# A change to a kernel

A Trainium2 kernel in Tile. Each change is traced through the code before it is run; then its result is given, and at the end why.

## The inputs

From the reference program:

~~~python
D_MODEL = 1024
BATCH = 1
SEQ = 1024
DEPTH = 2
DEC_BATCH = 8
DEC_SEQ = 4
PAST_LEN = 8192
PAGE_SIZE = 128
N_MIXERS = 2
GLA_HEADS = 4
GLA_DK = D_MODEL // 2
GLA_DV = D_MODEL
GLA_DK_HEAD = GLA_DK // GLA_HEADS
GLA_DV_HEAD = GLA_DV // GLA_HEADS
GLA_GATE_RANK = 16
GLA_TAU = 16.0
GLA_CHUNK = 64
GLA_IN = 2 * GLA_DK + 2 * GLA_DV + GLA_GATE_RANK
CONV_WIDTH = 3
D_FF = 4 * D_MODEL
N_GLA = (DEPTH + 1) // 2
N_CONV = DEPTH // 2
ALPHA = (2 * DEPTH) ** 0.25
BETA = (8 * DEPTH) ** -0.25
LN_EPS = 1e-5
RMS_EPS = 1e-6
kernel_name = "gla_shortconv_hybrid_step"
_drawn_inputs = setup_inputs
def setup_inputs(seed: int = 0) -> dict:
    key = jax.random.key(seed)
    ks = jax.random.split(key, 20)
    nrm = jax.random.normal
    f32 = jnp.float32
    return {
        "x_prompt": nrm(ks[0], (BATCH, SEQ, D_MODEL), f32),
        "x_sample": nrm(ks[1], (DEC_BATCH, DEC_SEQ, D_MODEL), f32),
        "state_gla": 0.5 * nrm(ks[2], (N_GLA, DEC_BATCH, GLA_HEADS, GLA_DK_HEAD, GLA_DV_HEAD), f32),
        "state_conv": nrm(ks[3], (N_CONV, DEC_BATCH, CONV_WIDTH - 1, D_MODEL), f32),
        "gla_w_in": nrm(ks[4], (N_GLA, D_MODEL, GLA_IN), f32) * D_MODEL ** -0.5,
        "gla_w_gate_up": nrm(ks[5], (N_GLA, GLA_GATE_RANK, GLA_DK), f32) * GLA_GATE_RANK ** -0.5,
        "gla_b_gate": 0.1 * nrm(ks[6], (N_GLA, GLA_DK), f32),
        "gla_norm_g": 1.0 + 0.01 * nrm(ks[7], (N_GLA, GLA_HEADS, GLA_DV_HEAD), f32),
        "gla_w_o": nrm(ks[8], (N_GLA, GLA_DV, D_MODEL), f32) * (GLA_DV ** -0.5 * BETA),
        "conv_w_in": nrm(ks[9], (N_CONV, D_MODEL, 3 * D_MODEL), f32) * D_MODEL ** -0.5,
        "conv_w_conv": nrm(ks[10], (N_CONV, CONV_WIDTH, D_MODEL), f32) * CONV_WIDTH ** -0.5,
        "conv_w_out": nrm(ks[11], (N_CONV, D_MODEL, D_MODEL), f32) * (D_MODEL ** -0.5 * BETA),
        "mlp_w_up": nrm(ks[12], (DEPTH, D_MODEL, D_FF), f32) * D_MODEL ** -0.5,
        "mlp_w_down": nrm(ks[13], (DEPTH, D_FF, D_MODEL), f32) * (D_FF ** -0.5 * BETA),
        "ln1_g": 1.0 + 0.01 * nrm(ks[14], (DEPTH, D_MODEL), f32),
        "ln1_b": 0.01 * nrm(ks[15], (DEPTH, D_MODEL), f32),
        "ln2_g": 1.0 + 0.01 * nrm(ks[16], (DEPTH, D_MODEL), f32),
        "ln2_b": 0.01 * nrm(ks[17], (DEPTH, D_MODEL), f32),
    }
def setup_inputs(seed=0):
    import zlib
    import numpy as np
    out = dict(_drawn_inputs(seed))
    spreads = {}
    factors = {'gla_norm_g': 25.161, 'ln1_g': 3.602, 'ln1_b': 3.472, 'ln2_g': 3.824, 'ln2_b': 10.027}
    for name, (base, spread) in spreads.items():
        noise = np.random.default_rng([zlib.crc32(name.encode()), seed]).standard_normal(out[name].shape)
        drawn = base * np.exp(spread * noise) if base else spread * noise
        out[name] = __import__('jax').numpy.asarray(drawn.astype(out[name].dtype))
    for name, factor in factors.items():
        out[name] = (out[name] * factor).astype(out[name].dtype)
    return out
~~~

## The kernel

This version passes the check below. Parts that the changes do not touch are left out, as marked.

~~~python
import math
from contextlib import ExitStack
import concourse.bass as bass
import concourse.tile as tile
from concourse import mybir
from concourse.masks import make_identity
from concourse._compat import with_exitstack
F32 = mybir.dt.float32
F32R = mybir.dt.float32r
U8 = mybir.dt.uint8
AF = mybir.ActivationFunctionType
ALU = mybir.AluOpType
PSUM = bass.MemoryType.PSUM
P = 128
D = 1024
KC = D // P
# ... lines 17 to 20 left out
NTOK = SEQ + NS
TGS = [(0, 384), (384, 384), (768, 288)]
TT = [(t * P, P) for t in range(8)] + [(SEQ, NS)]
H = 4
DK = 128
DV = 256
# ... lines 27 to 29 left out
DFF = 4096
ALPHA = 4 ** 0.25
LN_EPS = 1e-5
RMS_EPS = 1e-6
RINGW = 384
NRING = 8
KB = 1
PE_GHZ = 2.24
WARM = 8
D_VAR, D_RSTD, D_FIN = 6000, 500, 1000
NW = 4
# ... lines 41 to 46 stand in the diff
UP = (1, 2, 5, 6, 3, 7, 4)
DOWN = (7, 1, 6, 4, 2, 5, 3)
def f32(ap):
    return ap.bitcast(F32)
@with_exitstack
def hybrid_step(ctx, tc, x_prompt, x_sample, state_gla, state_conv, gla_w_in, gla_w_gate_up, gla_b_gate,
                gla_norm_g, gla_w_o, conv_w_in, conv_w_conv, conv_w_out, mlp_w_up, mlp_w_down,
                ln1_g, ln1_b, ln2_g, ln2_b,
                y_prompt, y_sample, gla_p, gla_s, conv_p, conv_s):
    nc = tc.nc
    V, A, G, PE = nc.vector, nc.scalar, nc.gpsimd, nc.tensor
    count = [0]
    const = ctx.enter_context(tc.tile_pool(name="const", bufs=1))
# ... lines 60 to 66 stand in the diff
    small = glac.enter_context(tc.tile_pool(name="small", bufs=2))
    def nm(s):
        count[0] += 1
        return f"{s}{count[0]}"
    def ps():
        return psp.tile([P, 512], F32, tag="ps", name=nm("ps"))
    def ring():
        return ringp.tile([P, RINGW], F32, tag="ring", name=nm("ring"))
    def raw():
        return rawp.tile([P, D], F32, tag="raw", name=nm("raw"))
    identity = const.tile([P, 144], F32, name="identity")
    ident = identity[:, :P]
    cbuf = const.tile([P, 384], F32, name="cbuf")
    make_identity(nc, ident)
    eps = const.tile([P, 2], F32, name="eps")
    epst = {e: eps[:, i:i + 1] for i, e in enumerate((LN_EPS, RMS_EPS))}
# ... lines 83 to 88 left out
    XH = [gx.tile([P, KC, n], F32R, name=f"XH{i}") for i, (_, n) in enumerate(TGS)]
    XL = [gx.tile([P, KC, n], F32R, name=f"XL{i}") for i, (_, n) in enumerate(TGS)]
    xs = gx.tile([P, KC, NS], F32, name="xs")
    zflat = zp.tile([P, KC * NTOK], F32, name="Z")
    Z = zflat.rearrange("p (k n) -> p k n", n=NTOK)
    ACC = [Z[:, :, t0:t0 + n] for t0, n in TGS]
    gconst = glac.enter_context(tc.tile_pool(name="gconst", bufs=1))
# ... lines 96 to 109 left out
    V.tensor_tensor(mask_sf.rearrange("p (s l) -> p s l", l=LSEQ),
                    mask_f[:NS, :NS].rearrange("p (s l) -> p s l", l=LSEQ),
                    blk.unsqueeze(2).to_broadcast([NS, NSEQ, LSEQ]), op=ALU.mult)
# ... lines 113 to 139 left out
    def add(src, shape, centered=False):
        units.append((src, shape, centered))
    for h in range(H):
        for base in (0, 512):
            add(wi[:, :, base + h * DK:base + (h + 1) * DK], [KC, P])
        for half in range(2):
            add(wi[:, half * 4:half * 4 + 4, 1024 + h * DV:1024 + (h + 1) * DV], [4, DV])
        for m in range(2):
            c0 = 2048 + h * DV + m * P
            add(wi[:, :, c0:c0 + P], [KC, P])
        for m in range(2):
            r0 = h * DV + m * P
            add(gla_w_o[0, r0:r0 + P, :], [KC, P], True)
# ... lines 153 to 155 left out
    def issue():
        if issued[0] >= len(units):
            return
        src, shape, centered = units[issued[0]]
        r = raw()
        rv = r.rearrange("p (a b) -> p a b", b=shape[1])
        if len(src.shape) == 2:
            src = src.rearrange("p (a b) -> p a b", b=shape[1])
        nc.sync.dma_start(rv, src)
        if shape == [4, DV]:
            raw_v.append(rv)
        hi = wp.tile([P, D], F32R, tag="whi", name=nm("whi"))
        lo = wp.tile([P, D], F32R, tag="wlo", name=nm("wlo"))
        if centered:
            mean = small.tile([P, 1], F32, tag="wmean", name=nm("wmean"))
            A.activation(hi, r, AF.Identity, accum_out=mean)
            V.tensor_scalar(mean, mean, -1.0 / D, None, op0=ALU.mult)
            A.activation(hi, r, AF.Identity, bias=mean)
            V.scalar_tensor_tensor(lo, r, mean, f32(hi), op0=ALU.add, op1=ALU.subtract)
        else:
            A.copy(hi, r)
            V.tensor_sub(lo, r, f32(hi))
        issued[0] += 1
        ready.append((hi.rearrange("p (a b) -> p a b", b=shape[1]), lo.rearrange("p (a b) -> p a b", b=shape[1])))
    def take():
        return ready.pop(0)
    clock = [0.0]
    later = []
    def cost(n, passes):
        clock[0] += passes * (n / PE_GHZ + 3.0)
    def after(key, *steps):
        later.append([clock[0] + steps[0][0], key, list(steps)])
    def run_one(chain):
        chain[2].pop(0)[1]()
        if chain[2]:
            chain[0] = clock[0] + chain[2][0][0]
        else:
            later.remove(chain)
    def tick():
        for chain in list(later):
            while chain[2] and chain[0] <= clock[0]:
                run_one(chain)
    def need(key):
        for chain in list(later):
            while chain[1] == key and chain[2]:
                run_one(chain)
    def mm(out, w, x, start=True, stop=True):
        PE.matmul(out, w, x, start=start, stop=stop)
        cost(out.shape[-1], 4)
    def mm3(out, wh, wl, xh, xl, first, last):
        PE.matmul(out, wh, xh, start=first, stop=False)
        PE.matmul(out, wh, xl, start=False, stop=False)
        PE.matmul(out, wl, xh, start=False, stop=last)
        cost(out.shape[-1], 3)
    def proj(unit, tg):
        wh, wl = unit
        n = TGS[tg][1]
        need(("x", tg))
        acc = ps()
        for k in range(KC):
            mm3(acc[:, :n], wh[:, k, :], wl[:, k, :], XH[tg][:, k, :], XL[tg][:, k, :], k == 0, k == KC - 1)
        tick()
        return acc
    def accumulate(us, hs, tg, first=False, last=None):
        n = TGS[tg][1]
        z = ACC[tg]
        while last is not None and tg in waiting:
            need(("centered", waiting[0]))
        sums = [None, None]
        nl = normed(tg) if last is not None else 0
        for m in range(KC):
# ... lines 227 to 234 stand in the diff
                V.tensor_add(z[:, m, :], z[:, m, :], acc[:, :n])
            if nl:
                sq = ring()
                A.activation(sq[:, :nl], z[:, m, :nl], AF.Square)
                e = 0 if m in (5, 7) else 1
                if sums[e] is None:
                    sums[e] = sq
                else:
                    (V, G)[e].tensor_add(sums[e][:, :nl], sums[e][:, :nl], sq[:, :nl])
            tick()
        if nl:
            layer_norm(tg, sums, *last)
    def normed(tg):
        return max(0, min(TGS[tg][1], TH - TGS[tg][0]))
    table = [None]
    def explog():
        if table[0] != "explog":
            tc.keep_in_program_order(A.preload_act_table_set("natural_log_exp_and_others"))
            table[0] = "explog"
    def rstd_of(var_ps, n, eps, scale=1.0, out=None):
        y = ring()
        explog()
        A.activation(y[:, :n], var_ps[:, :n], AF.Ln, scale=scale, bias=epst[eps])
        v = ring()
        V.tensor_scalar(v[:, :n], var_ps[:, :n], scale, eps, op0=ALU.mult, op1=ALU.add)
        A.activation(y[:, :n], y[:, :n], AF.Exp, scale=-0.5)
        t = ring()
        V.tensor_mul(t[:, :n], y[:, :n], y[:, :n])
        V.scalar_tensor_tensor(t[:, :n], t[:, :n], -0.5, v[:, :n], op0=ALU.mult, op1=ALU.mult)
        out = y if out is None else out
        V.scalar_tensor_tensor(out[:, :n], t[:, :n], 1.5, y[:, :n], op0=ALU.add, op1=ALU.mult)
        return out
    def mean_over(src, n):
        hi = ringp.tile([P, RINGW], F32R, tag="ring", name=nm("ring"))
        lo = ringp.tile([P, RINGW], F32R, tag="ring", name=nm("ring"))
        V.tensor_copy(hi[:, :n], src[:, :n])
        V.tensor_sub(lo[:, :n], src[:, :n], f32(hi[:, :n]))
        def product():
            out = ps()
            PE.matmul(out[:, :n], ones_r, hi[:, :n], start=True, stop=False)
            PE.matmul(out[:, :n], ones_r, lo[:, :n], start=False, stop=True)
            cost(n, 2)
            return out
        return product
    def layer_norm(tg, sums, pg, pb):
        n = normed(tg)
        z = ACC[tg][:, :, :n]
        box = {}
        def split():
            V.tensor_add(sums[0][:, :n], sums[0][:, :n], sums[1][:, :n])
            box["mean"] = mean_over(sums[0], n)
        def var():
# ... lines 287 to 303 stand in the diff
        if len(waiting) == 1:
            center_next()
    def center_next():
        tg = waiting[0]
        n = TGS[tg][1]
        z = ACC[tg]
        box = {}
        def total():
            need(("x", tg))
            s = box["s"] = cbuf
            G.tensor_add(s[:, :n], z[:, 0, :], z[:, 1, :])
            for k in range(2, KC):
                G.tensor_add(s[:, :n], s[:, :n], z[:, k, :])
        def split():
            box["mean"] = mean_over(box["s"], n)
        def mean():
            box["mu"] = box["mean"]()
        def less(k):
            pair = z[:, k:k + 2, :]
            V.tensor_tensor(pair, pair, box["mu"][:, :n].unsqueeze(1).to_broadcast([P, 2, n]), op=ALU.subtract)
        def done():
            waiting.pop(0)
            if waiting:
                center_next()
        after(("centered", tg), (1000, total), (9000, split), (1500, mean), (500, lambda: less(0)),
              *[(1000, lambda k=k: less(k)) for k in range(2, KC, 2)], (0, done))
    staged = []
    def load_x(t):
# ... lines 332 to 335 left out
        else:
            xr = raw()
            nc.sync.dma_start(xr[:tn, :], x_sample.rearrange("s l d -> (s l) d"))
        staged.append(xr)
    def transpose_x(t):
        t0, tn = TT[t]
        tg, off = t // 3, (t % 3) * P
        for kk in range(0, KC, 4):
            pt = ps().rearrange("p (k t) -> p k t", t=P)
            for k in range(4):
                PE.transpose(pt[:, k, :tn], staged[t][:tn, (kk + k) * P:(kk + k + 1) * P], ident[:tn, :tn])
            hi = XH[tg][:, kk:kk + 4, off:off + tn]
            A.copy(hi, pt[:, :, :tn])
            V.tensor_sub(XL[tg][:, kk:kk + 4, off:off + tn], pt[:, :, :tn], f32(hi))
    start = ctx.enter_context(ExitStack())
    start.enter_context(tc.manual_schedule(engines={mybir.EngineType.PE, mybir.EngineType.Activation,
                                                    mybir.EngineType.DVE}))
    wgl = ring()[:, :KC * RANK].rearrange("p (k r) -> p k r", r=RANK)
    idle = ps()
    for _ in range(WARM):
        PE.matmul(idle[:, :P], ones_d, ones_d, start=True, stop=True)
# ... lines 357 to 368 left out
    pqk = [proj(uqk[0], 0)]
    for t in range(3, 6):
        transpose_x(t)
    wg2 = ringp.tile([P, RINGW], F32R, tag="ring", name="wg2")[:, :KC * 2 * RANK].rearrange("p (k r) -> p k r", k=KC)
    V.tensor_copy(wg2[:, :, 0:RANK], wgl)
    V.tensor_sub(wg2[:, :, RANK:], wgl, f32(wg2[:, :, 0:RANK]))
    pqk.append(proj(uqk[1], 0))
    for t in range(6, 9):
        transpose_x(t)
    par_rows = raw()
# ... lines 379 to 385 left out
    col = {}
# ... lines 387 to 392 left out
        col[name] = row
        row += r
    par = const.tile([P, row], F32, name="par")
# ... lines 396 to 399 left out
    with tc.tile_pool(name="gp", bufs=3) as gp:
        def gt(tag, shape, bufs=3, dt=F32):
# ... lines 402 to 404 left out
        def low_rank(tg):
            n = TGS[tg][1]
            pg = ps()
# ... lines 408 to 412 left out
            V.tensor_sub(gl[tg][32:64, :], pg[:32, :n], f32(gl[tg][0:32, :]))
            A.copy(gl[tg][64:96, :], f32(gl[tg][0:32, :]))
        def gate(h, tg):
            n = TGS[tg][1]
            zp = ps()
            PE.matmul(zp[:, :n], w_gate[:, h * DK:(h + 1) * DK], gl[tg], start=True, stop=True)
            cost(n, 1)
            bias = par[:, col["b_gate"] + h:col["b_gate"] + h + 1]
            a = ring()
            explog()
            A.activation(a[:, :n], zp[:, :n], AF.Abs, bias=bias)
            mn = ring()
            V.tensor_scalar(mn[:, :n], zp[:, :n], bias, 0.0, op0=ALU.add, op1=ALU.min)
            A.activation(a[:, :n], a[:, :n], AF.Exp, scale=-1.0)
            A.activation(a[:, :n], a[:, :n], AF.Ln, bias=1.0)
            V.tensor_sub(mn[:, :n], mn[:, :n], a[:, :n])
            b = gt("b", [P, 384])
            for s0, s1, c in segments(tg):
                r0 = 0 if c == CH else 384
                V.tensor_tensor_scan(b[:, s0:s1], reset[:, r0:r0 + s1 - s0], mn[:, s0:s1], 0.0, op0=ALU.mult,
                                     op1=ALU.add)
            return b
        def queries_keys(h, tg, b, uq, uk, dec):
            n = TGS[tg][1]
            pq = pqk.pop(0) if pqk else proj(uq, tg)
            eb = ring()
            explog()
            A.activation(eb[:, :n], b[:, :n], AF.Exp, scale=1.0 / TAU)
            enb = ring()
            A.activation(enb[:, :n], b[:, :n], AF.Exp, scale=-1.0 / TAU)
            ekl = ring()
            last = gt("last", [P, 6], 2)
            d0 = tg * 6
            for s0, s1, c in segments(tg):
# ... lines 447 to 451 left out
                if c == CH:
                    ends = last[:, 0:nch]
                    V.tensor_copy(ends, b3[:, :, c - 1])
                    e2 = ends.rearrange("p (t c) -> p t c", c=2)
                    V.tensor_tensor(e2[:, :, 0], e2[:, :, 0], e2[:, :, 1], op=ALU.add)
                V.tensor_tensor(ekl[:, s0:s1].rearrange("p (c t) -> p c t", t=c),
                                ends.unsqueeze(2).to_broadcast([P, nch, c]), b3, op=ALU.subtract)
            A.activation(ekl[:, :n], ekl[:, :n], AF.Exp, scale=1.0 / TAU)
            q_ = gt("g", [P, 384], 9)
            V.scalar_tensor_tensor(q_[:, :n], pq[:, :n], DK ** -0.5, eb[:, :n], op0=ALU.mult, op1=ALU.mult)
            pk = pqk.pop(0) if pqk else proj(uk, tg)
# ... lines 463 to 472 left out
            V.tensor_tensor(qx[:, :nt * P].rearrange("p (c t) -> p c t", t=CH),
                            q_[:, :nt * P].rearrange("p (c t) -> p c t", t=CH),
                            fac[:, :2 * nt].unsqueeze(2).to_broadcast([P, 2 * nt, CH]), op=ALU.mult)
            return q_, k_, kk_, qx
        def rms(h, tg, o):
            n = TGS[tg][1]
# ... lines 479 to 482 left out
                A.activation(box["b"][:, :n], o[:, 1, :n], AF.Square)
                (V if tg == 2 else G).tensor_add(box["a"][:, :n], box["a"][:, :n], box["b"][:, :n])
            def split():
                box["mean"] = mean_over(box["a"], n)
            def var():
                box["var"] = box["mean"]()
            def norm():
                rstd = rstd_of(box["var"], n, RMS_EPS, D // DV)
                for m in range(2):
                    ncol = col["norm_g"] + h * 2 + m
# ... lines 493 to 501 stand in the diff
            sr = ring()
            A.activation(sr[:, :n], pr[:, :n], AF.Silu)
# ... lines 504 to 510 stand in the diff
        def core(h, qkk, uv, dec, o):
            state = {"S": None}
            dec2 = gt("dec2", [P, 8], 2)
            d3 = dec[:, 0:16].rearrange("p (t c) -> p t c", c=2)
            V.tensor_tensor(dec2, d3[:, :, 0], d3[:, :, 1], op=ALU.mult)
            def early(t):
                tg, off, tn = t // 3, (t % 3) * P, TT[t][1]
                sl = slice(off, off + tn)
                q_, k_, kk_, qx = qkk[tg]
                pk2 = ps()
                if t < 8:
                    PE.transpose(pk2[:, :P], kk_[:, sl], ident)
# ... lines 523 to 525 left out
                else:
                    kk4 = ring()[:, :P]
                    V.tensor_copy(kk4.rearrange("p (g t) -> p g t", g=4),
                                  kk_[:, sl].unsqueeze(1).to_broadcast([P, 4, NS]))
                    PE.transpose(pk2[:, :P], kk4, ident)
                    k2t = ring()[:, :2 * P]
                    for j in range(2):
                        V.tensor_scalar(k2t[:, j * P:(j + 1) * P], pk2[:, :P], seq[:, j:j + 1], None, op0=ALU.mult)
                psc = ps()
                mm(psc[:tn, :tn], k_[:, sl], q_[:, sl])
                if t < 8:
                    st = sT[t % 2]
                    V.copy_predicated(st, mask_p, psc[:, :P])
                    px = ps()
                    mm(px[:, :CH], k_[:, sl], qx[:, off + CH:off + P])
                    A.copy(st[0:CH, CH:P], px[:CH, :CH])
# ... lines 542 to 545 left out
            def sample_values():
                pv = ps()
                for half in range(2):
                    w = raw_v.pop(0)
                    for g in range(4):
                        PE.matmul(pv[g * NS:(g + 1) * NS, :DV], xs[:, half * 4 + g, :], w[:, g, :], start=half == 0,
                                  stop=half == 1)
                cost(DV, 8)
                v4 = gt("v4", [P, DV], 1)
                A.copy(v4, pv[:, :DV])
                return v4
            def values(t):
                tg, off, tn = t // 3, (t % 3) * P, TT[t][1]
                sl = slice(off, off + tn)
                pv = ps()
                if t == 8:
                    mm(pv[:NS, :DV], rep4, v4)
                else:
                    for k in range(KC):
                        wh, wl = uv[k // 4]
                        mm3(pv[:tn, :DV], XH[tg][:, k, sl], XL[tg][:, k, sl], wh[:, k % 4, :], wl[:, k % 4, :], k == 0,
                            k == KC - 1)
                vt = gt("vt", [P, DV], 2)
                if t == 8:
                    for g in range(4):
                        (V.tensor_copy, A.copy)[g % 2](vt[g * NS:(g + 1) * NS, :], pv[:NS, :DV])
                else:
                    A.copy(vt[:tn, :], pv[:tn, :DV])
                tick()
                return vt
            def chunks(t, k2t, st, vt):
                tg, off = t // 3, (t % 3) * P
                qx = qkk[tg][3]
                pkv = ps()
# ... lines 580 to 584 left out
                po = [ps(), ps()]
                for m in range(2):
                    mm(po[m][:, :P], vt[:, m * P:(m + 1) * P], st, stop=S is None)
                    if S is not None:
# ... lines 589 to 597 left out
            def sample(k2t, st, vt):
# ... lines 599 to 612 left out
                def outputs():
                    x = box.pop()
                    po = ps()
                    for m in range(2):
                        ms = slice(m * P, (m + 1) * P)
# ... lines 618 to 621 left out
                    after(("states",), (STEP, products), *[(STEP, lambda j=j: state(j)) for j in range(2)])
                def products():
                    box.extend(ps() for _ in range(4))
# ... lines 625 to 628 left out
                def state(j):
                    for g in range(4):
                        S = s0[j][:, g, :]
                        V.scalar_tensor_tensor(S, S, dec[:, 16 + 4 * j + g:17 + 4 * j + g],
                                               box[g][:, j * DV:(j + 1) * DV], op0=ALU.mult, op1=ALU.add)
                    nc.gpsimd.dma_start(gla_s[0, 4 * j:4 * j + 4, h].rearrange("s p v -> p s v"), s0[j])
                after(("sample",), (0, inter), (2000, outputs))
# ... lines 636 to 641 left out
            for t in range(9):
                if t == 5:
                    for half in range(2):
                        s0.append(raw().rearrange("p (s v) -> p s v", v=DV))
# ... lines 646 to 662 left out
        for tg in range(3):
            low_rank(tg)
        bs = [gate(0, tg) for tg in range(2)]
        start.close()
        held = None
        edge = ctx.enter_context(ExitStack())
        for h in range(H):
# ... lines 670 to 672 left out
            for tg in range(3):
                qkk.append(queries_keys(h, tg, bs[tg], uq, uk, dec))
                if tg == 0 and held is not None:
                    held()
                if (h, tg) == (0, 1):
                    bs.append(gate(0, 2))
            if h == 0:
# ... lines 680 to 682 left out
                for tg, (t0, n) in enumerate(TGS):
                    for k in range(KC):
                        G.tensor_add(ACC[tg][:, k, :], f32(XH[tg][:, k, :]), f32(XL[tg][:, k, :]))
# ... lines 686 to 691 left out
            ur = [take(), take()]
            uo = [take(), take()]
            last = h == H - 1
            hs = []
            def out(tg, hs=hs, uo=uo, h=h, last=last):
                accumulate(uo, hs[tg], tg, first=h == 0, last=(col["ln1g"], col["ln1b"]) if last else None)
                if tg == 2:
                    issue()
                    issue()
            for tg in range(3):
# ... lines 702 to 707 stand in the diff
                    issue()
                if not last:
                    if tg > 0:
                        out(tg - 1)
# ... lines 712 to 730 stand in the diff
    z2 = work.tile([P, KC * NTOK], F32, name="Z2")
    Z2 = z2.rearrange("p (k n) -> p k n", n=NTOK)
    SB = work.tile([P, NB, 512], F32, name="SB")
    cst = cbuf[:, 0:KC * 16].rearrange("p (j s) -> p j s", s=16)
    cnew = cbuf[:, KC * 16:KC * 34].rearrange("p (j s) -> p j s", s=18)
    HQ = {}
    def quads(p_, *qs):
        for q in qs:
            HQ[q] = [p_.tile([P, TH], F32, name=nm(f"H{q}_")) for s in range(NB)]
    quads(hp, 11, 22)
    quads(htop, 21, 12)
# ... lines 742 to 757 stand in the diff
        w = src.shape[-1]
        A.copy(hi[:, :w], src)
        V.tensor_sub(lo[:, :w], src, f32(hi[:, :w]))
        return hi, lo
    def load(queue, dst, src, **kw):
        if len(src.shape) == 3:
            dst = dst.rearrange("p (a b) -> p a b", b=src.shape[2])
        queue.dma_start(dst, src, **kw)
    def tq(t, i, j, k):
        return t[:, i * 4 + k, j * TH:(j + 1) * TH]
    def product(out, wh, wl, bh, bl, first, last, tiles=(0, 1), at=0, nt=NT, parts=(0, 1, 2)):
        for i, (w, b) in ((i, ((wh, bh), (wh, bl), (wl, bh))[i]) for i in parts):
            for n in tiles:
                c = at + n * 512
                PE.matmul(out[:, c:c + nt], w, b[:, n * nt:(n + 1) * nt], start=first and i == 0,
                          stop=last and i == parts[-1])
                cost(nt, 1)
    class Unit:
        def __init__(self, quad, plan, slot, *where, own=None):
            kind, self.blocks, self.leads = plan
            self.quad, self.slot, self.where = quad, slot, where or ("w", 3)
            self.sums = kind != "raw"
# ... lines 780 to 784 left out
            self.issued, self.parts, self.dst = 0, None, own
        def ready(self):
            return self.behind is None or self.behind.parts is not None
        def issue(self):
            i, b = self.issued, self.blocks[self.issued]
            self.issued += 1
            if self.dst is None:
                self.dst = SB[:, self.slot, :] if self.sums else wt()
            if b == "SB":
                self.reads.issue_all()
            src = SB[:, self.slot, :] if b == "SB" else self.quad(b)
            if i == 0 and self.fresh:
                load(nc.sync, self.dst, src)
            else:
                load(nc.gpsimd, self.dst, src, accum_op=ALU.add)
        def issue_all(self):
            while self.issued < len(self.blocks):
                self.issue()
        def split(self):
            self.issue_all()
# ... lines 805 to 810 stand in the diff
        s, v, y, t = (room[:, i, :] for i in range(4))
        box = {}
        def square(k):
            if k == 0:
                V.memset(t[:, 0:P], 1.0 / D)
                A.activation(s, z[:, 0, :], AF.Square)
            else:
                sq = tt()
                A.activation(sq, z[:, k, :], AF.Square)
                V.tensor_add(s, s, sq)
        def var():
            pv = box["var"] = ps2()
            for n in range(2):
                mm(pv[:, n * 512:n * 512 + NT], t[:, 0:P], s[:, n * NT:(n + 1) * NT])
        def rstd_():
            p = cols(box["var"])
            V.tensor_scalar(two(v), p, LN_EPS, None, op0=ALU.add)
            A.activation(two(y), p, AF.Ln, bias=epst[LN_EPS])
            A.activation(y, y, AF.Exp, scale=-0.5)
            V.tensor_mul(t, y, y)
            V.scalar_tensor_tensor(t, t, -0.5, v, op0=ALU.mult, op1=ALU.mult)
            V.scalar_tensor_tensor(y, t, 1.5, y, op0=ALU.add, op1=ALU.mult)
        def finish(zk, k, *rs):
            for c, r in rs:
                V.tensor_mul(zk[:, c], zk[:, c], r)
            g, b = (par[:, col[c] + k:col[c] + k + 1] for c in ("ln1g", "ln1b"))
            if k % 2:
                A.activation(zk, zk, AF.Identity, scale=g, bias=b)
            else:
                V.tensor_scalar(zk, zk, g, b, op0=ALU.mult, op1=ALU.add)
        def first(k):
            finish(Z[:, k, 0:TH], k, (slice(0, 384), cbuf), (slice(384, TH), identity))
            if k == KC - 1:
                make_identity(nc, ident)
        def second(k):
            finish(z[:, k, :], k, (slice(0, TH), y))
        after(("x", 1), *[(100, lambda k=k: first(k)) for k in range(4, KC)])
        after(("x", 2), (3000, lambda: square(0)), *[(100 * (k % 2), lambda k=k: square(k)) for k in range(1, KC)],
              (100, var), (100, rstd_),
              *[(100 * (k not in (3, 5)), lambda k=k: second(k)) for k in range(KC)])
    in_sb = {}
    ONE, TWO, SUM, ON1, ON2 = (11000,), (15000, 9000), (21000, 14000), (12000,), (17000, 9000)
    WUP = {1: ("raw", (11,), ONE), 2: ("raw", (12,), ONE), 5: ("sum", (21, 22), SUM), 6: ("on", (11,), ON1),
           3: ("on", (12,), ON1), 7: ("sum", (11, 21), SUM), 4: ("raw", (22,), ONE)}
    WDOWN = {7: ("raw", (11, 21), TWO), 1: ("raw", (11,), ONE), 6: ("raw", (11, "SB"), TWO), 4: ("raw", (22,), ONE),
             2: ("raw", (12,), ONE), 5: ("on", (), ()), 3: ("on", (11, 12), ON2)}
    EARLY = ("sum", (21, 22), SUM)
    OWN = ("raw", ("SB", 11, 12), (64000, 54000, 48000))
    steps = []
    def step(prep, work_, done, n=0, units=()):
        steps.append((prep, work_, done, n * 122, units))
    def hook(fn):
        step(None, None, fn)
    def up(x, pairs, relu):
        def blocks(prod, box):
            if prod == 1:
                return [split(tq(x, 0, 0, k), TH, "b", 5) for k in range(4)]
            if prod == 2:
                return [split(tq(x, 1, 0, k), TH, "b", 5) for k in range(4)]
            if prod == 3:
                return [split(tq(x, 1, 1, k), TH, "b", 5) for k in range(4)]
            out = []
            for k in range(4):
# ... lines 874 to 888 left out
                out.append(split(t, TH, "b", 5))
            return out
        def done(prod, s, acc):
            h11, h12, h21, h22 = (two(HQ[q][s]) for q in (11, 12, 21, 22))
            p = cols(acc)
            def final(h, sign):
                if relu:
                    A.activation(h, h, AF.Relu, scale=sign)
                    A.activation(h, h, AF.Square)
            if prod == 1:
                A.copy(h11, p)
                A.copy(h21, p)
            elif prod == 2:
                V.tensor_add(h11, h11, p)
                final(h11, 1.0)
            elif prod == 5:
                A.copy(h12, p)
                A.copy(h22, p)
            elif prod == 6:
                V.tensor_sub(h21, h21, p)
                V.tensor_add(h12, h12, h21)
            elif prod == 3:
                V.tensor_add(h12, h12, p)
                final(h12, 1.0)
            elif prod == 7:
                V.tensor_add(h21, h21, p)
                V.tensor_add(h22, h22, h21)
                final(h22, -1.0)
            else:
                V.tensor_add(h21, h21, p)
                if relu:
                    V.scalar_tensor_tensor(h21, h21, 0.0, h21, op0=ALU.min, op1=ALU.mult)
        box = {}
        for prod in UP:
            for i, (s, quad) in enumerate(pairs):
# ... lines 924 to 931 stand in the diff
                            need(("x", 1))
                        if prod == 5:
                            need(("ln", 1))
                            need(("x", 2))
                        box["b"] = blocks(prod, box)
                    b2["b"] = box["b"]
                def work_(b2=b2, early=(prod, i) == (1, 0)):
                    acc = b2["acc"] = ps2()
                    wh, wl = b2["w"]
                    for parts in ((0,), (2,), (1,)) if early else ((0, 1, 2),):
                        for k in range(4):
                            bh, bl = b2["b"][k]
                            product(acc, wh[:, k * P:(k + 1) * P], wl[:, k * P:(k + 1) * P], bh, bl, k == 0,
                                    k == 3 and 1 in parts, parts=parts)
                step(prep, work_, lambda prod=prod, s=s, b2=b2: done(prod, s, b2["acc"]), 24, (u,))
            if prod in hooks:
                hook(hooks.pop(prod))
    hooks = {}
    def down(z, pairs, last, final=False):
        def block(prod, s, part=slice(0, TH)):
            h11, h12, h21, h22 = (HQ[q][s] for q in (11, 12, 21, 22))
            src = {7: h12, 1: h11, 6: h11, 4: h12, 2: h21, 5: h11, 3: h22}[prod]
            if prod == 7:
                V.tensor_sub(h12, h22, h12)
            elif prod == 6:
                V.tensor_add(h11, h11, h12)
            elif prod == 4:
                V.tensor_sub(h12, h11, h21)
            out = split(src[:, part], TH, "b", 5)
# ... lines 961 to 963 left out
        def done(prod, m, acc):
# ... lines 965 to 973 left out
            elif prod == 1:
                A.copy(r, p)
                V.tensor_add(z11, z11, p)
            elif prod == 6:
# ... lines 978 to 981 left out
            elif prod == 4:
                V.tensor_sub(z21, z21, p)
            elif prod == 2:
                V.tensor_add(z11, z11, p)
            elif prod == 5:
# ... lines 987 to 990 left out
        parts = ((0, LAST), (LAST, TH)) if final else ((0, NT), (NT, TH))
        def done_part(prod, j, n, acc):
            lo, hi = parts[n]
            p = acc.rearrange("p (a b) -> p a b", b=512)[:, :, 0:hi - lo]
            z12, z22 = (z[:, i * 4 + 2 * j:i * 4 + 2 * j + 2, TH + lo:TH + hi] for i in range(2))
# ... lines 996 to 998 left out
        box = {}
        n = len(pairs)
        groups = [[i] for i in range(n - 2)] + [[n - 2, n - 1]]
        def down_units(prod, g, *where):
            if last and final and prod == 3:
# ... lines 1004 to 1006 left out
        for prod in DOWN[:5] if last else DOWN:
            accs = {}
            for g in groups:
                b2 = {}
# ... lines 1011 to 1022 left out
                def finish(prod=prod, g=g, accs=accs):
                    if n - 1 in g:
                        for m in range(4):
                            done(prod, m, accs[m])
# ... lines 1027 to 1032 left out
        for prod in DOWN[5:]:
            ws = {}
            for t in range(2):
                accs = {}
                for g in groups:
                    b2 = {}
# ... lines 1039 to 1056 left out
                    def finish(prod=prod, t=t, g=g, accs=accs):
                        if n - 1 in g:
                            for j in range(2):
                                done_part(prod, j, t, accs[j])
# ... lines 1061 to 1068 left out
    def rstd(pt, tn, p_):
# ... lines 1070 to 1077 left out
        A.activation(y, y, AF.Exp, scale=-0.5)
        V.tensor_scalar(v, mv[:tn, 1:2], LN_EPS, -0.5, op0=ALU.add, op1=ALU.mult)
        V.tensor_mul(a, y, y)
        V.tensor_scalar(a, a, v, 1.5, op0=ALU.mult, op1=ALU.add)
# ... lines 1082 to 1158 left out
    def conv(x, z):
# ... lines 1160 to 1163 left out
        def taps(row, j, cg, hh, bg, sign):
# ... lines 1165 to 1171 left out
            def add(o, i, k):
# ... lines 1173 to 1220 left out
    def conv_out(z):
        ln = col["ln1g"] + KC, col["ln1b"] + KC
        wbox = []
        for t in range(2):
            for mg in range(2):
                ws = {}
                for n in range(1 + t):
                    accs = {}
                    for k in range(KC):
                        b2, us = {}, []
# ... lines 1231 to 1251 left out
                        def finish(t=t, mg=mg, n=n, k=k, accs=accs):
                            if k < KC - 1:
                                return
                            for i, acc in accs.items():
                                if t == 0:
                                    zi = two(tq(z, mg, 0, i))
                                else:
                                    zi = z[:, mg * 4 + 2 * i:mg * 4 + 2 * i + 2, TH + n * NT:TH + (n + 1) * NT]
                                V.tensor_add(zi, zi, cols(acc))
                        step(prep, work_, finish, 12 if t else 24, us)
                    if (t, mg) == (0, 0):
                        hook(states)
                    elif (t, mg) == (0, 1):
                        hook(lambda: norm(z, 0, (0, 1, 2, 3, 4), *ln))
                    elif (t, mg) == (1, 1):
                        hook(lambda n=n: norm(z, 1, ((0, 1), (2, 3, 4))[n], *ln))
    def states_in():
        pc = ps2()
        for half in range(2):
            r = wt()
            hs = slice(half * 512, half * 512 + 512)
            nc.sync.dma_start(r[:2 * NSEQ, :], state_conv[0].rearrange("s w d -> (s w) d")[:, hs])
            for j in range(4):
                c = (half * 4 + j) * 16
                PE.transpose(pc[:, c:c + 16], r[:16, j * P:(j + 1) * P], ident[:16, :16])
        V.tensor_copy(cst, pc[:, :KC * 16].rearrange("p (j s) -> p j s", s=16))
    def states():
        for half in range(2):
            pc, cout = ps2(), wt()
            for j in range(4):
                PE.transpose(pc[:18, j * P:(j + 1) * P], cnew[:, half * 4 + j, :], ident)
            A.copy(cout[:18, :], pc[:18, 0:512])
            hs = slice(half * 512, half * 512 + 512)
            nc.gpsimd.dma_start(conv_p[0, 0][:, hs], cout[0:2, :])
            nc.gpsimd.dma_start(conv_s[0].rearrange("s w d -> (s w) d")[:, hs], cout[2:18, :])
# ... lines 1287 to 1289 left out
    def ending():
        room = big().rearrange("p a b -> p (a b)")
        end.extend(room[:, i * D:(i + 1) * D] for i in range(2))
        for i, src in enumerate((ln2_g, ln2_b)):
            nc.gpsimd.dma_start(end[i], src[1:2, :].to_broadcast([P, D]))
        rows_later((0, 1, 2, 3), 6000)
    def rows_later(tiles, each):
        for i, t in enumerate(tiles):
            box = []
            after(("end",), (500 + i * each, lambda t=t, box=box: box.extend(rows_out(t))),
                  (9000, lambda box=box: box[0]()), (9000, lambda box=box: box[1]()))
    def rows_out(t):
        t0, tn = ROWS[t]
        pt = turned(Z2, t0, tn)
        mean, r, _ = rstd(pt, tn, work)
# ... lines 1305 to 1310 left out
        for i in range(2):
            cs = slice(i * 512, i * 512 + 512)
            V.scalar_tensor_tensor(yt[:tn, cs], pt[:tn, cs], mean, end[0][:tn, cs], op0=ALU.subtract, op1=ALU.mult)
            if t >= 7:
                V.scalar_tensor_tensor(yt[:tn, cs], yt[:tn, cs], r, end[1][:tn, cs], op0=ALU.mult, op1=ALU.add)
# ... lines 1316 to 1318 left out
        return (lambda: nc.gpsimd.dma_start(yt[:tn, :], end[1][:tn, :], accum_op=ALU.add),
                lambda: store(slice(0, D)))
    last_tokens()
    mlp(0, Z, Z2)
    conv(Z2, Z)
    mlp(1, Z, Z2)
    todo = [prep for prep, *_ in steps if prep is not None]
    at, dmas = 0, []
    for *_, ns, units in steps:
        for u in units:
            dmas += [(at - lead, u) for lead in u.leads]
        at += ns
    dmas.sort(key=lambda d: d[0])
    n_ready = n_run = at = 0
    def queues():
        stack = ExitStack()
# ... lines 1335 to 1340 stand in the diff
                todo[n_ready]()
                n_ready += 1
            for d in [d for d in dmas if d[0] <= at + ns and d[1].ready()]:
                dmas.remove(d)
                if d[1].issued < len(d[1].blocks):
                    d[1].issue()
            work_()
            n_run += 1
        at += ns
        done()
        tick()
        if n_run == NB:
            order_.close()
            edge.close()
            order_ = queues()
    order_.close()
    need(("end",))
# ... lines 1358 to 1364 left out
def kernel(**inputs):
# ... lines 1366 to 1370 left out
    for name in _INS:
        a = _np.ascontiguousarray(inputs[name])
        arrays[f"in_{name}"] = a
        args.append(nc.dram_tensor(f"in_{name}", a.shape, mybir.dt.from_np(a.dtype), kind="ExternalInput").ap())
    for i, (shape, dtype) in enumerate(_OUTS):
        dt = mybir.dt.from_np(_np.dtype(dtype))
        args.append(nc.dram_tensor(f"out_{i}", shape, dt, kind="ExternalOutput").ap())
# ... lines 1378 to 1380 left out
    return tuple(r.results[0][f"out_{i}"] for i in range(len(_OUTS)))
~~~

## The check

Each version is built for the chip and then run in the instruction-level simulator with its race detector on. The run must end, and the outputs must be finite and agree with the reference within bounds. A version can fail by a data race, a semaphore race, a deadlock, NaN or inf, wrong values, a read of memory that it has not written, or a refusal by the build. The simulator fills memory that was never written with NaN and refuses most reads of bytes that still belong to an earlier tile. Tile gives a tile its slot at its first write; tiles of one tag take their slots in the order in which the code first writes them, while other ready work may be reordered; a deadlock over slots is found when the kernel is built. The race detector takes semaphore waits and drains, with what follows from them, as order. Queue order serves between TensorE's matmuls and transposes, except in the row-tile case below; on another engine it does not order a compute instruction's write after an earlier compute instruction's read, whatever the distance. It also counts as data races, when nothing orders them, two engines on one PSUM bank and 32-partition quadrant, reads included; two matmuls from different row tiles of one tiling mode into one bank and quadrant; and two Pool instructions in which different Q7 cores both read or both write the same 16 partitions, the cores being counted from each operand's start partition. A wait on an engine's compute instruction covers its earlier compute instructions. Most reads of SBUF or PSUM bytes last written under another tensor's name are refused, padding included.

## Change 1, to the kernel above

~~~diff
--- before.py
+++ after.py
@@ -41,6 +41,7 @@
 STEP = 800
 NT = 264
 LAST = 272
+FIRST = (0, 1, 2, 3, 4, 5, 6, 7)
 TH = 2 * NT
 NB = 8
 AHEAD = 2
@@ -60,7 +61,8 @@
     zp = ctx.enter_context(tc.tile_pool(name="zp", bufs=1))
     glac = ctx.enter_context(ExitStack())
     gx = glac.enter_context(tc.tile_pool(name="gx", bufs=1))
-    psp = glac.enter_context(tc.tile_pool(name="psp", bufs=8, space=PSUM))
+    banks = ctx.enter_context(ExitStack())
+    psp = banks.enter_context(tc.tile_pool(name="psp", bufs=8, space=PSUM))
     rawp = glac.enter_context(tc.tile_pool(name="rawp", bufs=3))
     wp = glac.enter_context(tc.tile_pool(name="wp", bufs=NW))
     ringp = glac.enter_context(tc.tile_pool(name="ringp", bufs=NRING))
@@ -227,8 +229,6 @@
             acc = ps()
             for i, ((wh, wl), (hh, hl)) in enumerate(zip(us, hs)):
                 mm3(acc[:, :n], wh[:, m, :], wl[:, m, :], hh, hl, i == 0, i == len(us) - 1)
-            if last is not None and (tg, m) == (2, 0):
-                tick()
             if first:
                 V.scalar_tensor_tensor(z[:, m, :], z[:, m, :], ALPHA, acc[:, :n], op0=ALU.mult, op1=ALU.add)
             else:
@@ -287,17 +287,20 @@
             box["var"] = box["mean"]()
         def rstd():
             box["rstd"] = rstd_of(box["var"], n, LN_EPS, out=identity if tg else cbuf)
-        def finish(k):
-            pair = z[:, k:k + 2, :]
-            V.tensor_tensor(pair, pair, box["rstd"][:, :n].unsqueeze(1).to_broadcast([P, 2, n]), op=ALU.mult)
-            for i in (k, k + 1):
-                g, b = par[:, pg + i:pg + i + 1], par[:, pb + i:pb + i + 1]
-                if i == k:
-                    A.activation(z[:, i, :], z[:, i, :], AF.Identity, scale=g, bias=b)
-                else:
-                    V.tensor_scalar(z[:, i, :], z[:, i, :], g, b, op0=ALU.mult, op1=ALU.add)
-        d_var, d_rstd, d_fin = (1500, 100, 0) if tg else (D_VAR - 1500, D_RSTD, D_FIN)
-        after(("x", tg), (1500, split), (d_var, var), (d_rstd, rstd), *[(d_fin, lambda k=k: finish(k)) for k in range(0, 4, 2)])
+        after(("x", tg), (1500, split), (1500 if tg else D_VAR - 1500, var), (D_RSTD, rstd))
+    def normed_pair(tg, k):
+        n = normed(tg)
+        z, y = ACC[tg][:, :, :n], (cbuf, identity)[tg]
+        pair = z[:, k:k + 2, :]
+        def times():
+            V.tensor_tensor(pair, pair, y[:, :n].unsqueeze(1).to_broadcast([P, 2, n]), op=ALU.mult)
+        def affine(E, i):
+            g, b = (par[:, col[c] + i:col[c] + i + 1] for c in ("ln1g", "ln1b"))
+            if E is A:
+                A.activation(z[:, i, :], z[:, i, :], AF.Identity, scale=g, bias=b)
+            else:
+                V.tensor_scalar(z[:, i, :], z[:, i, :], g, b, op0=ALU.mult, op1=ALU.add)
+        return times, lambda: affine(A, k), lambda: affine(V, k + 1)
     waiting = []
     def center(tg):
         waiting.append(tg)
@@ -493,9 +496,9 @@
                     V.scalar_tensor_tensor(o[:, m, :n], o[:, m, :n], par[:, ncol:ncol + 1], rstd[:, :n],
                                            op0=ALU.mult, op1=ALU.mult)
             after(("rms", tg), (300, squares), (1500, split), (1500, var), (500, norm))
-        def gated(tg, m, ur, o):
+        def gated(tg, m, ur, o, pr=None, E=A):
             n = TGS[tg][1]
-            pr = proj(ur, tg)
+            pr = proj(ur, tg) if pr is None else pr
             if tg == 2:
                 need(("sample",))
             need(("rms", tg))
@@ -504,7 +507,7 @@
             table[0] = "silu"
             V.tensor_mul(sr[:, :n], o[:, m, :n], sr[:, :n])
             hh = gt("g", [P, 384], 9, F32R)
-            A.copy(hh[:, :n], sr[:, :n])
+            (A.copy if E is A else V.tensor_copy)(hh[:, :n], sr[:, :n])
             hl = gt("g", [P, 384], 9, F32R)
             V.tensor_sub(hl[:, :n], sr[:, :n], f32(hh[:, :n]))
             return hh[:, :n], hl[:, :n]
@@ -702,6 +705,7 @@
                 if last and tg == 2:
                     out(0)
                     out(1)
+                    break
                 hs.append([gated(tg, m, ur[m], o[tg]) for m in range(2)])
                 if tg == 2:
                     issue()
@@ -712,19 +716,42 @@
                     if tg == 0:
                         bs = []
                     bs.append(gate(h + 1, tg))
-            if last:
-                edge.enter_context(tc.manual_schedule(engines={mybir.EngineType.DVE, mybir.EngineType.Activation}))
-                out(2)
-            else:
+            if not last:
                 held = lambda out=out: out(2)
-    explog()
-    for tg in range(2):
-        need(("x", tg))
+        edge.enter_context(tc.manual_schedule(engines={mybir.EngineType.DVE, mybir.EngineType.Activation}))
+        n2 = TGS[2][1]
+        pr = proj(ur[0], 2)
+        need(("x", 0))
+        hs.append([gated(2, 0, ur[0], o[2], pr)])
+        pairs0 = [normed_pair(0, k) for k in (0, 2)]
+        for f in pairs0[0]:
+            f()
+        pr = proj(ur[1], 2)
+        hs[2].append(gated(2, 1, ur[1], o[2], pr, V))
+        for f in pairs0[1][:1]:
+            f()
+        need(("x", 1))
+        accs = [None] * KC
+        parts2 = list(zip(uo, hs[2]))
+        for ms in ((0, 1, 2), *[(m,) for m in range(3, KC)]):
+            for i, ((wh, wl), (hh, hl)) in enumerate(parts2):
+                for m in ms:
+                    if i == 0:
+                        accs[m] = ps()
+                    PE.matmul(accs[m][:, :n2], wh[:, m, :], hh, start=i == 0, stop=False)
+                    PE.matmul(accs[m][:, :n2], wl[:, m, :], hh, start=False, stop=False)
+                    PE.matmul(accs[m][:, :n2], wh[:, m, :], hl, start=False, stop=i == 1)
+                    cost(n2, 3)
+        for f in pairs0[1][1:]:
+            f()
+        def add_out(m):
+            V.tensor_add(ACC[2][:, m, :], ACC[2][:, m, :], accs[m][:, :n2])
     glac.close()
     def pool(name, **kw):
         return tc.tile_pool(name=name, bufs=1, reuse_waits="tile", **kw)
+    ops = ctx.enter_context(pool("ops"))
     work = ctx.enter_context(pool("work"))
-    psq = ctx.enter_context(pool("psq", space=PSUM))
+    psq = []
     hp = ctx.enter_context(pool("hp"))
     top = ctx.enter_context(ExitStack())
     htop = top.enter_context(pool("htop"))
@@ -742,16 +769,16 @@
     def two(ap):
         return ap.rearrange("p (a b) -> p a b", b=NT)
     def ps2():
-        return psq.tile([P, 1024], F32, tag="ps2", bufs=4, name=nm("pq"))
+        return psq[0].tile([P, 1024], F32, tag="ps2", bufs=4, name=nm("pq"))
     def cols(ps_):
         return ps_.rearrange("p (a b) -> p a b", b=512)[:, :, 0:NT]
     def wt():
-        return work.tile([P, 512], F32, tag="raw", bufs=6, name=nm("raw"))
+        return ops.tile([P, 512], F32, tag="raw", bufs=6, name=nm("raw"))
     def tt():
         return work.tile([P, TH], F32, tag="tt", bufs=2, name=nm("tt"))
     def big():
         return work.tile([P, 4, TH], F32, tag="big", bufs=1, name=nm("big"))
-    def split(src, n, tag, bufs, p_=work):
+    def split(src, n, tag, bufs, p_=ops):
         p_ = p_[0] if isinstance(p_, list) else p_
         hi = p_.tile([P, n], F32R, tag=tag + "h", bufs=bufs, name=nm(tag + "h"))
         lo = p_.tile([P, n], F32R, tag=tag + "l", bufs=bufs, name=nm(tag + "l"))
@@ -805,6 +832,41 @@
             dst = SB[:, self.slot, :] if self.dst is None else self.dst
             self.parts = split(dst, 512, *self.where)
             return self.parts
+    def border(u):
+        u.issue_all()
+        w = [ops.tile([P, 512], F32R, tag=t, bufs=3, name=nm(t)) for t in ("wh", "wl")]
+        b = [[], []]
+        def high(k):
+            t = ops.tile([P, TH], F32R, tag="bh", bufs=5, name=nm("bh"))
+            A.copy(t, Z[:, k, 0:TH])
+            b[0].append(t)
+        def low(k):
+            t = ops.tile([P, TH], F32R, tag="bl", bufs=5, name=nm("bl"))
+            V.tensor_sub(t, Z[:, k, 0:TH], f32(b[0][k]))
+            b[1].append(t)
+        (times, even, odd), (times2, even2, odd2) = (normed_pair(1, k) for k in (0, 2))
+        A.copy(w[0], u.dst)
+        times()
+        even()
+        high(0)
+        odd()
+        times2()
+        even2()
+        odd2()
+        for m in FIRST[:2]:
+            add_out(m)
+        V.tensor_sub(w[1], u.dst, f32(w[0]))
+        for k in range(1, 4):
+            high(k)
+            low(k - 1)
+        low(3)
+        for m in FIRST[2:]:
+            add_out(m)
+        banks.close()
+        psq.append(ctx.enter_context(pool("psq", space=PSUM)))
+        u.parts = tuple(w)
+        given.append(list(zip(*b)))
+    given = []
     def last_tokens():
         z = Z[:, :, TH:2 * TH]
         room = big()
@@ -924,8 +986,10 @@
                 b2 = {}
                 u = Unit(quad, WUP[prod], s)
                 def prep(prod=prod, i=i, u=u, b2=b2):
-                    b2["w"] = u.split()
-                    if i == 0:
+                    b2["w"] = u.parts or u.split()
+                    if i == 0 and given:
+                        box["b"] = given.pop()
+                    elif i == 0:
                         if prod == 1:
                             need(("ln", 0))
                         if prod == 2:
@@ -1335,6 +1399,7 @@
         stack.enter_context(tc.manual_schedule(engines={nc.sync.engine, nc.gpsimd.engine}))
         return stack
     order_ = queues()
+    border(steps[0][4][0])
     for _, work_, done, ns, _ in steps:
         if work_ is not None:
             while n_ready < min(len(todo), n_run + 1 + AHEAD):
~~~

### Trace

1. The hunks in order.
- `FIRST` is a new tuple of m indices 0 to 7.
- `psp` (8 banks, tag "ps") moves to a stack `banks` that outlives `glac`.
- A tick inside `accumulate` for (2, 0) goes.
- `layer_norm` ends at `rstd`, into `cbuf` or `identity`. `normed_pair` holds the multiply and the two affines.
- `gated` takes a ready `pr` and a copy engine.
- The last head breaks out at tg 2. Its gating, tg 0 pairs and output product follow the loop, into eight "ps" tiles `accs`.
- The final `explog()` and the two `need(("x", tg))` go.
- Pool `ops` takes tags raw, wh/wl and bh/bl from `work`. `psq` becomes a list filled later.
- `border` prepares the first unit and blocks, runs `add_out`, closes `banks` and opens `psq`.
- `prep` uses `u.parts` and `given`. `border(steps[0][4][0])` precedes the loop.

2. Does the break lose work? At tg 2 of h = 3, `out(0)` and `out(1)` run first. The skipped body did the two `gated` calls and `issue()`. The gating is redone after the loop: `hs.append([gated(2, 0, ...)])`, then `hs[2].append(gated(2, 1, ...))`, so `hs[2]` has two (hh, hl) pairs and `zip(uo, hs[2])` matches `mm3`'s operands. `uo` was already taken, and each head takes its 8 units, so the 32 units were issued by then. Nothing is lost.

3. Clock chains. A 384-column projection costs 24 * (384/2.24 + 3) = 4186, and a 288-column one 3158. The last head's sample chain starts in `core`. It meets four 4186-unit projections (tg 0 and 1), then the sixteen ticks of `out(0)` and `out(1)`. Its inter, outputs, products and two states (2000 + 3 * 800) are done before tg 2, so no states chain survives to `glac.close()`. The rms chain needs 3800 and `gated` also demands it.

4. Was the centring of tg 2 guarded only by the dropped `accumulate(…, 2, last=…)`? The printed delays of one centring sum to 15000 clock units, those of three to 45000, before tick rounding. One head costs roughly 23000 each for queries/keys, values, gates and output. The call to `center` is in left-out lines after the h = 0 test; if it stands there, all three finish before the last head's output product. `out(1)` still demands the tg 1 centring. In value, the output weights are centred, so adding `acc` commutes with subtracting the mean. No stale `cbuf` use remains on that path.

5. Layer norm of tg 0: split at 1500, var at 4500 later, rstd at 500 more, 6500 in all. `out(1)` costs 8 * 1047 = 8376 with ticks, and `need(("x", 0))` finishes any rest before `pairs0`. `normed_pair(0, k)` reads 384 columns of `cbuf`, all written by `rstd_of`. Tg 1: the first tg 2 projection's tick runs split (1500 <= 3158), the second runs var, and `need(("x", 1))` runs rstd into 144 columns of `identity`, which is exactly the `[P, 144]` tile. `border` reads it after. The last head's transposes stand earlier in the code, so Tile orders the overwrite behind them.

6. Who normalises what? For tokens 0 to 383, `pairs0[0]` does k = 0, 1 fully; `pairs0[1][:1]` multiplies 2, 3 and `pairs0[1][1:]` applies gain and bias. For tokens 384 to 527 `border` runs `times, even, high(0), odd, times2, even2, odd2`. `high(0)` reads row 0 after both affines of row 0. `high(1)` to `high(3)` and the `low` calls come after rows 1 to 3 are finished. Rows 4 to 7 still belong to `first(k)`. Each row is scaled once.

7. PSUM: can eight live accumulators starve? The last tiles before `accs[0]` include `out(1)`'s eight, pr0, pr1 and two variance tiles, one for tg 0 and one for tg 1. Their readers are V.tensor_add, Silu and `rstd_of`, all earlier in code than the manual DVE/ACT instructions of `border`. None of those readers waits on an `accs` matmul. `accs[7]` takes the last free bank; nothing more comes from "ps". Each m owns a bank: first trip (0, 1, 2) runs i = 0 with `start=True` on its first matmul, then i = 1, whose third matmul stops; m = 5 alone and m = 7 alone do the same. The Trainium skill's PSUM page says a start clears bits over the whole bank on the written quadrants, and here no two groups share a bank.

8. Who orders `psq` against `accs`? `add_out` for 0, 1 and then `FIRST[2:]` reads all eight, then `banks.close()` and `psq` with `reuse_waits="tile"`. The first `ps2()` write in a step's `work_` comes later in code, so it waits for the DVE reads. A bank clash between PE and DVE is therefore covered. Could something call `ps2()` before `psq` is filled? The printed callers (`var`, `work_`, `states_in`, `states`) are functions; the immediate parts of `mlp` and `conv` are left out, so nothing printed shows such a call.

9. Closing `glac` while `psp` is open: `psp` is the only printed PSUM pool at that time, and the SBUF pools close among themselves. Later `top` closes `htop` after `psq` opened, again in different memories. No printed line shows a refusal.

10. SBUF: tags raw 6 * 2048, wh and wl 3 * 2048 each, bh and bl 5 * 2112 each move between pools and keep their counts. Growth is nil. `split` has its default `p_=ops`, defined after `ops`. `border` uses the same tags, shapes and bufs as `split(..., "w", 3)` and `"b", 5`.

11. `border(u)` on the first unit: plan ("raw", (11,)), so `issue_all` makes `wt()` and loads once. The scheduled list still holds u, but `d[1].issued < len(d[1].blocks)` stops a second load. `u.parts = tuple(w)` makes `prep` skip `split`. The first trip readies three preps: w plus two splits fill three "wh" slots. `given` is four (hi, lo) pairs, popped for prod 1 of the first mlp; the second mlp finds it empty. The bypassed `need(("ln", 0))` has no printed chain at that time.

12. Are the second-half tokens complete before `square(0)`? The `("x", 2)` chain is registered in `last_tokens`, but no tick runs before `border` finishes its `add_out`, so Z is whole. The tg 1 tail (528 to 767) had its sum in `out(1)`.

13. Activation tables: silu in `gated(2, 1)`, then `rstd_of` calls `explog()` under `need(("x", 1))`, so Ln and Exp later find the same set. Dropping the separate `explog()` changes nothing there.

14. Engine cycles in `border`: `A.copy(w[0], u.dst)` waits for the sync load, which waits for earlier users of freed SBUF. The accumulators wait on `hh`, `hl` and `uo`, all earlier. No loop of waits forms. V copying into F32R is an ordinary SBUF write.

15. Weighing: the riskiest new access is the first `psq` write over the banks of `accs`, closed by the eight `add_out` calls before `banks.close()` and by the tile waits of `psq`. What stays open is left-out code: the centring call, early `ps2()` uses and what `steps[0]` is. The forecast is a pass.

Verdict before the run: it passes the check (chance of passing: 77 in 100).

### Result

The version passed the check.

## Why change 1 passed

A near version deadlocked:

~~~text
DeadlockException: Deadlock detected!
Tile bh1231_6072 (needed by I-6074, InstTensorCopy from kernel.py::786) is waiting for a slot of tag 'bh' of pool 'ops' (bufs=5); all of that tag's slots are held by bh1183_5784, bh1184_5793, bh1186_5797, bh1188_5801, bh1229_6068.
Tile raw1258_6277 (needed by I-6278, InstDMACopy from kernel.py::792) is waiting for a slot of tag 'raw' of pool 'ops' (bufs=6); all of that tag's slots are held by raw1224_6032, raw1237_6084, raw1242_6120, raw1246_6163, raw1250_6200, raw1254_6237.
If the tiles on a line above must be live at the same time, raise bufs= for their tag or give some of them another tag.
  line 1444, in kernel: with tile.TileContext(nc) as tc:
~~~

From that version to this one:

~~~diff
--- before.py
+++ after.py
@@ -747,5 +747,5 @@
         def add_out(m):
             V.tensor_add(ACC[2][:, m, :], ACC[2][:, m, :], accs[m][:, :n2])
-    print("LATER", [(c[1], len(c[2])) for c in later]); glac.close()
+    glac.close()
     def pool(name, **kw):
         return tc.tile_pool(name=name, bufs=1, reuse_waits="tile", **kw)
@@ -834,5 +834,4 @@
             return self.parts
     def border(u):
-        nonlocal given
         u.issue_all()
         w = [ops.tile([P, 512], F32R, tag=t, bufs=3, name=nm(t)) for t in ("wh", "wl")]
@@ -867,6 +866,6 @@
         psq.append(ctx.enter_context(pool("psq", space=PSUM)))
         u.parts = tuple(w)
-        given = list(zip(*b))
-    given = None
+        given.append(list(zip(*b)))
+    given = []
     def last_tokens():
         z = Z[:, :, TH:2 * TH]
@@ -989,6 +988,6 @@
                 def prep(prod=prod, i=i, u=u, b2=b2):
                     b2["w"] = u.parts or u.split()
-                    if i == 0 and u.parts and given and "b" not in box:
-                        box["b"] = given
+                    if i == 0 and given:
+                        box["b"] = given.pop()
                     elif i == 0:
                         if prod == 1:
~~~

The most fragile new link is the hand-over of the four hi/lo pairs that `border` builds. `up` runs at least once for `mlp(0, Z, Z2)` and again for `mlp(1, Z, Z2)`, each call with a fresh `box`. Tag `bh` has `bufs=5`, and `border` fills four of those slots.

This version does `given.append(list(zip(*b)))` and, in `prep`, `box["b"] = given.pop()`. The first product-1 step empties the list, and every later product goes to `blocks(prod, box)`. The border tiles are thus last read in that first product.

The near version kept `given` set and tested `u.parts and given and "b" not in box`. `u.split()` has already set `u.parts`, so that term filters nothing, and the next `up`'s new `box` took the old tiles again. Their releases then waited for that later read. In the message, `bh1183`, `bh1184`, `bh1186` and `bh1188` are likely the border's four and `bh1229` the first block of product 2. `bh1231`, the next block, finds no slot, and work before the later read cannot proceed. The `raw` line is likely a consequence.

The rule comes from the message and from Tile's release after all accessors: a slot is held until its tile's last use in code.

The trace in hindsight. The forecast was right. Step 11 decided it: the pairs are popped for product 1 of the first mlp and "the second mlp finds it empty", which is the line the near version lacked. It did not weigh the five `bh` slots against a late reader; step 10 only counted them.



Step 4 rested on the left-out `center` call, and its centring cost is rough: the printed delays sum to 15000 before tick rounding. Step 8 left early `ps2()` callers open and step 9 the pool closing order; step 11 left the bypassed `need(("ln", 0))` open. The pass settles all of these for the simulator. A chip run was not run.

To carry over. When blocks prepared ahead are handed to a closure that several calls share, check that the hand-over is consumed once, because one later reader keeps the slots of the tiles it reads held and can deadlock the build.
